# A change to a kernel

A Trainium2 kernel in raw Bass. Each change is traced through the code before it is run; then its result is given, and at the end why.

## The inputs

From the reference program:

~~~python
D_MODEL = 1024
BATCH = 1
SEQ = 256
DEPTH = 2
N_MIXERS = 2
N_RWKV_LAYERS = (DEPTH + 1) // 2
N_GMLP_LAYERS = DEPTH // 2
N_MEM = 256
RWKV_HEAD = 64
RWKV_HEADS = D_MODEL // RWKV_HEAD
LORA_DECAY = 64
LORA_AAA = 64
LORA_GATE = 160
GN_EPS = 64e-5
GMLP_CHUNK = 128
GMLP_WIDTH = 2 * D_MODEL
GMLP_GROUP_DIM = 128
GMLP_GROUPS = GMLP_WIDTH // GMLP_GROUP_DIM
XATTN_HEADS = 4
XATTN_HEAD_DIM = D_MODEL // XATTN_HEADS
D_FF = 2816
RMS_EPS = 1e-6
N_A_LAYERS = DEPTH // 2
N_B_LAYERS = DEPTH - N_A_LAYERS
A_HEADS = 8
A_KEY_DIM = 128
A_VAL_DIM = D_MODEL // A_HEADS
A_FORGET_DIM = A_HEADS * A_KEY_DIM
A_VAL_WIDTH = A_HEADS * A_VAL_DIM
A_IN_WIDTH = 2 * A_FORGET_DIM + 2 * A_VAL_WIDTH
A_CHUNK = 64
B_WINDOWS = (128, 512, 2048)
B_DILATIONS = (1, 4, 16)
B_GROUPS = 3
B_HEADS = 16
B_HEAD_DIM = D_MODEL // B_HEADS
B_QKV_WIDTH = B_GROUPS * B_HEADS * B_HEAD_DIM
B_BLOCK = 128
NUM_BUCKETS = 32
MAX_DISTANCE = 2048
EPS = 1e-6
_drawn_inputs = setup_inputs
def setup_inputs(seed=0):
    out = dict(first_inputs(seed))
    for name, value in second_inputs(seed + 1).items():
        if name != "x":
            out[name + "_2"] = value
    return out
def setup_inputs(seed=0):
    import zlib
    import numpy as np
    out = dict(_drawn_inputs(seed))
    spreads = {}
    factors = {'mem_norm': 4.624,
     'xattn_norm': 7.285,
     'rwkv_w1': 3.633,
     'rwkv_w2': 3.595,
     'rwkv_k_k': 2.846,
     'rwkv_ln_b': 6.795,
     'gmlp_v_norm': 5.664,
     'k_gain_2': 4.108,
     'b_q_gain_2': 3.857}
    for name, (base, spread) in spreads.items():
        noise = np.random.default_rng([zlib.crc32(name.encode()), seed]).standard_normal(out[name].shape)
        drawn = base * np.exp(spread * noise) if base else spread * noise
        out[name] = __import__('jax').numpy.asarray(drawn.astype(out[name].dtype))
    for name, factor in factors.items():
        out[name] = (out[name] * factor).astype(out[name].dtype)
    return out
~~~

## The kernel

This version passes the check below. Parts that the changes do not touch are left out, as marked.

~~~python
from contextlib import ExitStack
import math
import numpy as np
import concourse.bass as bass
from concourse import mybir
F32 = mybir.dt.float32
F32R = mybir.dt.float32r
I32 = mybir.dt.int32
ALU = mybir.AluOpType
ACT = mybir.ActivationFunctionType
AX = mybir.AxisListType
P = 128
T = 256
D = 1024
NC = D // P
F = 2816
FC = F // P
RING = 4
WIDE = FC // 2
# ... lines 20 to 28 left out
    def wait(self, eng, label):
        eng.wait_ge(self.sem, self.counts.get(label, 1))
class Stage:
    def __init__(self, name, tiles, per_tile, width):
        self.name, self.tiles, self.per_tile, self.width = name, tiles, per_tile, width
        self.slabs = tiles * per_tile
        self.iters = self.slabs // RING
        assert self.slabs % RING == 0
def pack_columns(names_and_widths):
    at, out = 0, {}
    for name, width in names_and_widths:
# ... lines 40 to 50 left out
COL, N_COLS = pack_columns(VECTORS)
# ... lines 52 to 54 left out
GROUPS = 3
# ... lines 56 to 93 left out
def plan(blocks):
    st = []
# ... lines 96 to 121 left out
    base, row = 0, {8: 0, WIDE: 0}
    for s in out:
        s.base, s.row = base, row[s.width]
# ... lines 125 to 131 left out
GAIN_OF = {"ffn0": "ffn1_norm0", "rwkv": "mix_norm0", "xattn0": "xattn_norm0", "ffn1": "ffn2_norm0",
# ... lines 133 to 135 left out
UNSPLIT = ("final_norm", "mix_norm0")
def run(eng, stage, body, between=None):
# ... lines 138 to 153 left out
class Resources:
    def __init__(self, nc, ctx, io, counts):
# ... lines 156 to 161 left out
        self.hi = sb("hi", [P, RING, WIDE * P], F32R)
        self.lo = sb("lo", [P, RING, WIDE * P], F32R)
# ... lines 164 to 172 left out
        self.base = -(-nc.sbuf_base // 64) * 64
# ... lines 174 to 190 left out
        self.bank = [ctx.enter_context(nc.psum_tensor(f"bank{b}", [P, 512], F32)) for b in range(8)]
# ... lines 192 to 194 left out
        self.lo_ready = sem("lo_ready")
        self.slab_used = sem("slab_used")
        self.banks_freed = sem("banks_freed")
# ... lines 198 to 215 left out
        self.act_done = Steps(sem("mixer_activations"), counts.setdefault("mixer_activations", {}))
        self.dve_done = Steps(sem("mixer_vectors"), counts.setdefault("mixer_vectors", {}))
        self.pool_done = Steps(sem("mixer_pool"), counts.setdefault("mixer_pool", {}))
        self.loads_before = 0
    def at(self, name, offset, shape, dt=F32):
# ... lines 221 to 226 left out
    def v1(self, name, c):
# ... lines 228 to 230 left out
class Shared:
# ... lines 232 to 238 left out
    def act_hi(self, act, s, q, width, turn):
        k, w = self.k, width * P
        if not width:
            return
        act.wait_ge(k.landed[q], 16 * (turn + 1))
        if not (isinstance(s, int) and s < RING):
            act.wait_ge(k.slab_used, s - (RING - 1))
        act.activation(k.hi[:, q, :w], k.raw[:, q, :w], ACT.Copy).then_inc(k.hi_ready, 1)
    def dve_lo(self, dve, s, q, width):
        k = self.k
        if not width:
            return
        w = width * P
        dve.wait_ge(k.hi_ready, s + 1)
        dve.tensor_tensor(k.lo[:, q, :w], k.raw[:, q, :w], k.hi[:, q, :w].bitcast(F32),
                          ALU.subtract).then_inc(k.lo_ready, 1)
    def sp_stage(self, sp, st):
        k = self.k
        src, w = (k.io["w8"], 8 * P) if st.width == 8 else (k.io["w11"], WIDE * P)
        def body(i, _):
            for q in range(RING):
                s = st.base + RING * i + q
                if not (isinstance(s, int) and s < RING):
                    sp.wait_ge(k.lo_ready, s - (RING - 1))
                sp.dma_start(k.raw[:, q, :w], src[bass.ds(st.row + RING * i + q, 1), :, :].rearrange(
                    "a p w -> p (a w)")).then_inc(k.landed[q], 16)
        first = 1 if st.base == 0 else 0
# ... lines 266 to 275 left out
    def pe_slab(self, pe, s, bank, moving, ready=None, chunks=range(NC), first=True, whole=True, spare=3):
        k, q = self.k, s % RING
        pe.wait_ge(k.lo_ready, s + 1)
        pe.wait_ge(k.banks_freed, RING + s + 1 - spare)
        out = bank[:, :T]
        for kc in chunks:
            if ready:
                ready(kc)
            xh, xl = moving(kc)
            wh, wl = (w[:, q, kc * P:(kc + 1) * P] for w in (k.hi, k.lo))
            last = kc == NC - 1
            pe.matmul(out, wh, xh, start=first and kc == 0, stop=False)
            pe.matmul(out, wh, xl, start=False, stop=False)
            mm = pe.matmul(out, wl, xh, start=False, stop=last)
        if whole:
            mm.then_inc(k.slab_used, 1)
    def keys_hi(self, act, c):
        k = self.k
        act.activation(k.Kh[:, c, :], k.X[:, c, :], ACT.Copy, scale=k.v1("kv_norm", c)).then_inc(k.kv_hi, 1)
    def keys_lo(self, dve, c):
        k = self.k
        dve.wait_ge(k.kv_hi, c + 1)
        dve.scalar_tensor_tensor(k.Kl[:, c, :], k.X[:, c, :], k.v1("kv_norm", c), k.Kh[:, c, :].bitcast(F32),
                                 ALU.mult, ALU.subtract).then_inc(k.kv_lo, 1)
    def act_stage(self, act, st, follow=None, between=None):
        k = self.k
        def body(i, ahead):
            for q in range(RING):
                if follow:
# ... lines 305 to 311 stand in the diff
                if chunks.start and middle:
                    middle()
                for q in range(2):
                    s, last = st.base + q, chunks.stop == st.width
                    if not last:
                        pe.wait_ge(k.lo_ready, s + 1)
                        pe.wait_ge(k.banks_freed, s + 1)
                    for kc in chunks:
                        ready(0, kc)
                        xh, xl = moving(0, kc)
                        wh, wl = (w[:, q, kc * P:(kc + 1) * P] for w in (k.hi, k.lo))
                        pe.matmul(k.bank[q][:, :T], wh, xh, start=kc == 0, stop=False)
                        pe.matmul(k.bank[q][:, :T], wh, xl, start=False, stop=False)
                        mm = pe.matmul(k.bank[q][:, :T], wl, xh, start=False, stop=last)
                    if last:
                        mm.then_inc(k.slab_used, 1)
        def body(i, skip=0):
            for q in range(skip, RING):
                s, kg = st.base + RING * i + q, q % st.per_tile
                pe.wait_ge(k.lo_ready, s + 1)
                if kg == 0:
                    pe.wait_ge(k.banks_freed, s + 1)
                out = k.bank[q - kg][:, :T]
                for kc in range(st.width):
                    if q < st.per_tile:
                        ready(kg, kc)
                    xh, xl = moving(kg, kc)
                    wh, wl = (w[:, q, kc * P:(kc + 1) * P] for w in (k.hi, k.lo))
                    first, last = kg == kc == 0, kg == st.per_tile - 1 and kc == st.width - 1
                    pe.matmul(out, wh, xh, start=first, stop=False)
# ... lines 342 to 352 stand in the diff
        elif after_first:
            first_pair(None if late else after_first)
            body(0, 2)
            if late:
                after_first()
            with pe.Fori(1, st.iters) as i:
                body(i)
        else:
            with pe.Fori(0, st.iters) as i:
                body(i)
    def pe_first_stage(self, pe, st, late=False):
        self.split_n["pe"] += NC
        self.pe_stage_h(pe, st, lambda: self.norm(pe, "pe"), late)
    def pe_stage_h(self, pe, st, after_first=None, late=False, rest=False):
        k, n = self.k, self.split_n["pe"] - NC
        self.pe_stage(pe, st, lambda kg, kc: (k.Hh[:, kc, :], k.Hl[:, kc, :]),
                      lambda kg, kc: pe.wait_ge(k.h_lo, n + kc + 1), after_first=after_first, late=late, rest=rest)
    def dve_project(self, dve, st, dest, scaled=True, before=None, between=None):
        k = self.k
        if scaled:
            dve.wait_ge(k.rstd_ready, self.norm_n["dve"])
        def body(i, ahead):
            for q in range(RING):
                s = st.base + RING * i + q
                dve.wait_ge(k.slab_used, s + 1)
                if before:
                    before(i, q)
                if scaled:
                    ins = dve.tensor_tensor(dest(i, q), k.bank[q][:, :T], k.R[:], ALU.mult)
                else:
                    ins = dve.tensor_copy(dest(i, q), k.bank[q][:, :T])
                ins.then_inc(k.banks_freed, 1)
                self.dve_lo(dve, s + RING, q, ahead)
        run(dve, st, body, between)
    def prep(self, eng, e, src, gain, c, split=True, square=True, wait=None):
        k = self.k
        ns, nq = self.split_n[e] + c, self.square_n[e] + c
        if e == "act":
            if wait:
                wait(c)
            if split:
                eng.activation(k.Hh[:, c, :], src[:, c, :], ACT.Copy, scale=k.v1(gain, c)).then_inc(k.h_hi, 1)
# ... lines 395 to 413 left out
    def prep_all(self, eng, e, src, gain, split=True, square=True, wait=None):
        for c in range(NC):
            self.prep(eng, e, src, gain, c, split, square, wait)
        self.prepped(e, split, square)
    def prepped(self, e, split=True, square=True):
        self.split_n[e] += NC * split
        self.square_n[e] += NC * square
    def act_resid(self, act, st, gain, keys=False):
        k, split = self.k, gain not in UNSPLIT
        for c in range(NC):
# ... lines 424 to 426 left out
            if gain:
                self.prep(act, "act", k.X, gain, c, split,
                          wait=lambda _: act.wait_ge(k.banks_freed, RING + s + st.per_tile))
# ... lines 430 to 437 left out
    def dve_resid(self, dve, st, coef, gain, keys=False):
        k, split = self.k, gain not in UNSPLIT
        late = st.per_tile == 1
        def prepare(c):
            dve.wait_ge(k.banks_freed, RING + st.base + (c + 1) * st.per_tile)
            self.prep(dve, "dve", k.X, gain, c, split)
        for c in range(NC):
            s = st.base + c * st.per_tile
            dve.wait_ge(k.slab_used, s + st.per_tile)
            dve.scalar_tensor_tensor(k.X[:, c, :], k.bank[s % RING][:, :T], coef, k.X[:, c, :],
                                     ALU.mult, ALU.add).then_inc(k.banks_freed, st.per_tile)
# ... lines 449 to 486 left out
class FeedForward:
    def __init__(self, sh, name, order, nxt, keys_next=False, keys_now=False):
        self.sh, self.k, self.n, self.next_gain = sh, sh.k, order, nxt
        self.keys_next, self.keys_now = keys_next, keys_now
        self.st_in, self.st_out = sh.stage[f"ffn_in{name[3]}"], sh.stage[f"ffn_out{name[3]}"]
    def pe(self, pe):
        sh, k = self.sh, self.k
        sh.pe_first_stage(pe, self.st_in, late=self.n == 0)
        done = 2 + FC * self.n
        sh.pe_stage(pe, self.st_out,
                    lambda kg, kc: (k.Ah[:, kg * WIDE + kc, :], k.Al[:, kg * WIDE + kc, :]),
                    lambda kg, kc: pe.wait_ge(k.al_ready, done + WIDE * kg + kc + 1))
    def act(self, act):
        sh, k, st = self.sh, self.k, self.st_in
# ... lines 501 to 503 left out
        def body(i, ahead):
            for j in range(2):
                m, s = 2 * i + j, st.base + RING * i + 2 * j
                g = FC * self.n + m
                turn = st.base // RING + i + 1
                act.wait_ge(k.gate_scaled, g + 1)
                act.wait_ge(k.a_ready, g + 1)
                act.activation(k.sgate[:, j, :], k.gate[:, j, :], ACT.Silu).then_inc(k.silu_done, 1)
                sh.act_hi(act, s + RING, 2 * j, ahead, turn)
                sh.act_hi(act, s + 1 + RING, 2 * j + 1, ahead, turn)
                act.wait_ge(k.a_ready, g + 3)
                act.activation(k.Ah[:, bass.ds(m, 1), :].rearrange("p a t -> p (a t)"), k.act32[:, j, :],
                               ACT.Copy).then_inc(k.ah_ready, 1)
        run(act, st, body)
        sh.act_resid(act, self.st_out, self.next_gain, self.keys_next)
    def dve(self, dve):
        sh, k, st = self.sh, self.k, self.st_in
# ... lines 521 to 525 left out
        def body(i, ahead):
            for j in range(2):
                m, s = 2 * i + j, st.base + RING * i + 2 * j
                g = FC * self.n + m
                dve.wait_ge(k.slab_used, s + 1)
                dve.wait_ge(k.silu_done, g + 1)
                dve.tensor_tensor(k.gate[:, j, :], k.bank[2 * j][:, :T], k.R[:], ALU.mult).then_inc(k.gate_scaled, 1)
                sh.dve_lo(dve, s + RING, 2 * j, ahead)
                dve.wait_ge(k.slab_used, s + 2)
                dve.wait_ge(k.a_ready, g + 1)
                dve.tensor_tensor(k.up[:, j, :], k.bank[2 * j + 1][:, :T], k.R[:], ALU.mult).then_inc(k.banks_freed, 2)
                dve.wait_ge(k.silu_done, g + 3)
                dve.wait_ge(k.banks_freed, RING + s + 2)
                dve.wait_ge(k.al_ready, g + 1)
                dve.tensor_tensor(k.act32[:, j, :], k.sgate[:, j, :], k.up[:, j, :], ALU.mult).then_inc(k.a_ready, 1)
                sh.dve_lo(dve, s + 1 + RING, 2 * j + 1, ahead)
                dve.wait_ge(k.ah_ready, g + 1)
                dve.wait_ge(k.a_ready, g + 3)
                dve.tensor_tensor(k.Al[:, bass.ds(m, 1), :].rearrange("p a t -> p (a t)"), k.act32[:, j, :],
                                  k.Ah[:, bass.ds(m, 1), :].rearrange("p a t -> p (a t)").bitcast(F32),
                                  ALU.subtract).then_inc(k.al_ready, 1)
        run(dve, st, body)
        sh.dve_resid(dve, self.st_out, 0.5, self.next_gain, self.keys_next)
class Memory:
    def __init__(self, sh):
        self.sh, self.k, self.st = sh, sh.k, sh.stage["mem_kv"]
# ... lines 552 to 554 left out
    def pe_half(self, pe, i):
        sh, k, n = self.sh, self.k, self.sh.split_n["pe"]
        s, half = i // 2, i % 2
        sh.pe_slab(pe, self.st.base + s, k.bank[s], lambda kc: (k.Hh[:, kc, :], k.Hl[:, kc, :]),
                   (lambda kc: pe.wait_ge(k.h_lo, n + kc + 1)) if s == 0 else None, chunks=range(4 * half, 4 * half + 4),
                   first=half == 0, whole=half == 1, spare=RING)
    def pe_rest(self, pe):
        sh = self.sh
        sh.split_n["pe"] += NC
        sh.pe_stage_h(pe, self.st, rest=True)
    def pe_values(self, pe):
        k = self.k
        for b in range(4):
            pe.wait_ge(k.banks_freed, RING + self.st.base + NC + 2 * b + 2)
            for j in range(4):
                c, half = 2 * b + j // 2, j % 2
                ins = pe.transpose(k.bank[4 + b][:, j * P:(j + 1) * P], self.VT[:, c, half * P:(half + 1) * P], k.ident)
            k.pe_done.done(ins, f"mem.vt{b}")
# ... lines 573 to 580 left out
        st = self.st
        self.sh.act_hi(act, st.base + s + RING, s % RING, st.width if s + RING < st.slabs else st.ahead, (st.base + s) // RING + 1)
    def dve_slab(self, dve, s):
        sh, k, st = self.sh, self.k, self.st
        at, q = st.base + s, s % RING
# ... lines 586 to 588 left out
        dve.wait_ge(k.slab_used, at + 1)
        dve.tensor_tensor(out, k.bank[q][:, :T], k.R[:], ALU.mult).then_inc(k.banks_freed, 1)
# ... lines 591 to 598 left out
class CrossAttention:
    HEADS, DH = 4, 256
    def __init__(self, sh, name, nxt):
        self.sh, self.k, self.name, self.next_gain = sh, sh.k, name, nxt
# ... lines 603 to 610 left out
        self.st = k.at(n + "st", a + 32 * KB, [P, 4, 4, 2])
    def pe(self, pe):
        sh, k, n = self.sh, self.k, self.name
        sh.pe_first_stage(pe, self.sq)
        def scores(h):
            pe.wait_ge(k.banks_freed, RING + self.sq.base + 2 * h + 2)
            if h == 0:
                pe.wait_ge(k.rstd_ready, sh.norm_n["pe"])
                k.act_done.wait(pe, "mem.v3")
# ... lines 620 to 656 left out
        sh, k, n = self.sh, self.k, self.name
# ... lines 658 to 681 left out
        sh, k, n = self.sh, self.k, self.name
# ... lines 683 to 709 left out
class GatedMlp:
    G = 16
    def __init__(self, sh, name, nxt):
        self.sh, self.k, self.next_gain = sh, sh.k, nxt
# ... lines 714 to 716 left out
        self.U, self.V = self.UV[:, :self.G, :], self.UV[:, self.G:, :]
# ... lines 718 to 731 left out
        sh, k, G = self.sh, self.k, self.G
# ... lines 733 to 763 left out
        sh, k, st = self.sh, self.k, self.uv
# ... lines 765 to 788 left out
    def dve(self, dve):
        sh, k, st = self.sh, self.k, self.uv
# ... lines 791 to 802 left out
        for b in range(8):
            k.pe_done.wait(dve, f"g.sv{b}")
            ps = k.bank[4 + b % 4][:].rearrange("p (g c t) -> p g c t", g=2, c=2)
            bs = self.BS[:, 2 * b:2 * b + 2, :].unsqueeze(2).broadcast_to([P, 2, 2, P])
# ... lines 807 to 820 left out
        self.sh, self.k, self.next_gain = sh, sh.k, nxt
# ... lines 822 to 836 left out
class Hgrn2:
    H = 8
    def __init__(self, sh, name, nxt):
        self.sh, self.k, self.next_gain = sh, sh.k, nxt
# ... lines 841 to 843 left out
        self.Q, self.CUM, self.K, self.V, self.G = (big(n, a + 8 * KB * j) for j, n in enumerate(("Q", "CUM", "K", "V", "G")))
# ... lines 845 to 853 left out
    def pe(self, pe):
        sh, k, H = self.sh, self.k, self.H
# ... lines 856 to 893 left out
        for b in range(4):
# ... lines 895 to 902 left out
            for j in range(2):
                h = 2 * b + j
                v0, v1 = self.VT[:, 0, h * P:(h + 1) * P], self.VT[:, 1, h * P:(h + 1) * P]
# ... lines 906 to 924 left out
    def act(self, act):
        sh, k, H = self.sh, self.k, self.H
# ... lines 927 to 931 left out
        def project(x, dst=None):
            st = sh.stage[f"hgrn_{x}"]
            def silu(i, q):
                act.wait_ge(k.banks_freed, RING + st.base + RING * i + q + 1)
                a = dst[:, bass.ds(RING * i + q, 1), :].rearrange("p a t -> p (a t)")
                act.activation(a, a, ACT.Silu).then_inc(k.proj_act, 1)
            sh.act_stage(act, st, silu if dst else None)
# ... lines 939 to 978 left out
    def dve(self, dve):
        sh, k, H, C = self.sh, self.k, self.H, self.C
# ... lines 981 to 994 left out
        def project(x, dst):
            sh.dve_project(dve, sh.stage[f"hgrn_{x}"],
                           lambda i, q: dst[:, bass.ds(RING * i + q, 1), :].rearrange("p a t -> p (a t)"))
# ... lines 998 to 1086 left out
class Dilated:
    ORDER = tuple((x, g) for x in "kqv" for g in range(GROUPS))
    def __init__(self, sh, name, nxt):
        self.sh, self.k, self.next_gain = sh, sh.k, nxt
        k, a = sh.k, sh.k.A0
        nc = k.nc
        self.base = sh.stage["dil_k0"].base
        self.so = sh.stage["dil_o"]
        self.K = [k.at(f"dK{z}", a + 3 * z * KB, [P, GROUPS, T]) for z in range(2)]
# ... lines 1096 to 1103 left out
        self.st = k.at("dst", a + 37 * KB, [P, 4, 2, 2])
# ... lines 1105 to 1124 left out
        sh, k = self.sh, self.k
# ... lines 1126 to 1130 left out
    def pe(self, pe):
        sh, k = self.sh, self.k
# ... lines 1133 to 1165 left out
        moving = lambda kc: (self.Oh[:, kc, :], self.Ol[:, kc, :])
        ready = lambda kc: k.dve_done.wait(pe, f"d.ol{kc}")
# ... lines 1168 to 1170 left out
        sh.pe_slab(pe, s, k.bank[0], moving, ready, chunks=range(last - 1), whole=False)
# ... lines 1172 to 1199 left out
    def pe_values(self, pe, c):
        k = self.k
        k.dve_done.wait(pe, f"d.v{c}")
        k.act_done.wait(pe, f"d.rq{c}")
        if c:
            k.dve_done.wait(pe, f"d.o{2 * c - 1}")
        if c >= 2:
            k.dve_done.wait(pe, f"d.ol{c - 2}")
        for half in range(2):
            for g in range(GROUPS):
                j = GROUPS * half + g
                out = k.bank[7][:, j * P:(j + 1) * P] if j < 4 else k.bank[3][:, (j - 4) * P:(j - 3) * P]
                ins = pe.transpose(out, self.VF[:, g, half * P:(half + 1) * P], k.ident)
        k.pe_done.done(ins, f"d.vt{c}")
# ... lines 1214 to 1250 left out
        for half in range(2):
# ... lines 1252 to 1257 left out
    def pe_heads(self, pe, c):
# ... lines 1259 to 1261 left out
        if c == NC - 1:
            k.dve_done.wait(pe, f"d.ol{c - 1}")
        for half in range(2):
# ... lines 1265 to 1267 left out
        sh, k = self.sh, self.k
# ... lines 1269 to 1340 left out
        k.act_done.done(act.activation(r, r, ACT.Exp, scale=-0.5), f"d.rq{c}")
    def act_values(self, act, c):
        k = self.k
        k.pe_done.wait(act, f"d.vt{c}")
        flat = self.VT[:].rearrange("p h g f -> p (h g f)")
# ... lines 1346 to 1350 left out
        for half in range(2):
# ... lines 1352 to 1368 left out
    def dve(self, dve):
        sh, k = self.sh, self.k
        d = lambda ins, label: k.dve_done.done(ins, label)
        kg, qg = (k.vec[:, COL[n]:COL[n] + GROUPS] for n in ("k_gain", "q_gain"))
        d(dve.scalar_tensor_tensor(self.GG[:], kg, HEAD ** -0.5, qg, ALU.mult, ALU.mult), "d.gg")
        for c in range(NC):
            z = c % 2
            for i, (x, g) in enumerate(self.ORDER):
# ... lines 1377 to 1379 left out
                dve.wait_ge(k.slab_used, s + 1)
# ... lines 1381 to 1387 left out
                ins.then_inc(k.banks_freed, 1)
                if g == GROUPS - 1:
                    dve.wait_ge(k.banks_freed, RING + s + 1)
# ... lines 1391 to 1433 left out
        for half in range(2):
# ... lines 1435 to 1444 left out
        for half in range(2):
# ... lines 1446 to 1453 left out
class Rwkv7:
# ... lines 1455 to 1457 left out
        self.sh, self.k, self.next_gain = sh, sh.k, nxt
        k = sh.k
        self.st = {x: sh.stage[f"rwkv_{x}"] for x in "rkvo"}
# ... lines 1461 to 1463 left out
        self.split = {"r": (big("Sah", 16, F32R), big("Sal", 24, F32R)), "v": (big("Sbh", 32, F32R), big("Sbl", 40, F32R))}
# ... lines 1465 to 1467 left out
        self.R, self.K, self.V, self.SIG, self.A, self.G = (big(n, kb) for n, kb in
            (("R", 72), ("K", 80), ("V", 48), ("SIG", 88), ("A", 96), ("G", 56)))
# ... lines 1470 to 1506 left out
    def pe(self, pe):
        sh, k, st = self.sh, self.k, self.st
        sh.norm(pe, "pe")
# ... lines 1510 to 1516 stand in the diff
        k.dve_done.wait(pe, "r.xw1")
# ... lines 1518 to 1524 left out
        for x, bank, cols in (("g", 7, slice(0, 128)), ("h", 4, slice(128, 160))):
# ... lines 1526 to 1543 left out
        for pair in range(4):
            n = 8 + pair
            k.act_done.wait(pe, f"r.l2{n - 4}")
            for j in range(2):
                out, f = k.bank[4 + pair][:, j * T:(j + 1) * T], slice((2 * pair + j) * P, (2 * pair + j + 1) * P)
# ... lines 1549 to 1561 stand in the diff
        sh.memory.pe_values(pe)
        sh.pe_stage(pe, st["o"], lambda kg, kc: (self.Oh[:, kc, :], self.Ol[:, kc, :]),
                    lambda kg, kc: k.dve_done.wait(pe, f"r.ol{kc}"))
    def pe_round(self, pe, n):
        steps = {}
        if 0 <= n < NC:
            steps.update(self.pe_invert(pe, n))
        if 0 <= n - 1 < NC:
            steps.update(self.pe_after(pe, n - 1))
# ... lines 1571 to 1585 stand in the diff
            if i == 0:
                k.dve_done.wait(pe, f"r.ct5{c}")
            if i == 4:
                k.act_done.wait(pe, f"r.x1{c}")
# ... lines 1590 to 1592 left out
            if i == 5:
                k.dve_done.wait(pe, f"r.gt{c}")
# ... lines 1595 to 1602 left out
    def pe_key_norm(self, pe, p):
        k = self.k
        k.act_done.wait(pe, f"r.sq{p}")
        if p >= 2:
            k.dve_done.wait(pe, f"r.g2a{p - 2}")
        elif p:
            k.dve_done.wait(pe, "r.max0")
        else:
            k.act_done.wait(pe, "r.l211")
        k.pe_done.done(pe.matmul(k.bank[7][:, :T], k.head_ones, self.SQ[:], start=True, stop=True), f"r.rb{p}")
    def pe_finish(self, pe, o):
        k = self.k
        def mean():
            k.act_done.wait(pe, f"r.y{o}")
            k.dve_done.wait(pe, f"r.ys{o}")
            if o + 2 < NC:
                k.dve_done.wait(pe, f"r.g1b{o + 2}")
# ... lines 1620 to 1622 left out
        def bs():
            k.dve_done.wait(pe, f"r.bp{o}")
            if o + 2 < NC:
                k.act_done.wait(pe, f"r.t1{o + 2}")
            k.pe_done.done(pe.matmul(k.bank[5][:, :T], k.head_ones, self.BP[:], start=True, stop=True), f"r.bs{o}")
        def var():
            k.act_done.wait(pe, f"r.ysq{o}")
            k.dve_done.wait(pe, f"r.ht{o}")
            k.pe_done.done(pe.matmul(k.bank[6][:, :T], k.head_ones, self.YSQ[:], start=True, stop=True), f"r.var{o}")
        return {"mean": mean, "bs": bs, "var": var}
    def pe_before(self, pe, c):
        k, z, AR = self.k, c % 2, self.ar(c)
        def l():
            if c >= 2:
                k.act_done.wait(pe, f"r.x1{c - 2}")
                k.act_done.wait(pe, f"r.y{c - 2}")
            else:
# ... lines 1640 to 1645 stand in the diff
                    ins = pe.matmul(k.bank[(2, 7)[e]][self.rows(i), hf * CHUNK:(hf + 1) * CHUNK], AR[f, hf, 0, i * CHUNK:(i + 1) * CHUNK],
                                    self.bk(c, 0)[f, at:at + CHUNK], start=True, stop=True, skip_group_check=True)
            k.pe_done.done(ins, f"r.l{c}")
        def gram(kind, banks, label):
            for hf in range(2):
                for e in range(2):
                    f = self.rows(e)
                    ins = pe.matmul(k.bank[banks[e]][:, hf * T:(hf + 1) * T], self.bk(c, kind)[f, hf * P:(hf + 1) * P],
                                    AR[f, hf, :, :].rearrange("p k t -> p (k t)"), start=True, stop=True)
# ... lines 1655 to 1661 stand in the diff
                k.dve_done.wait(pe, f"r.gt{c - 2}")
            elif c:
                k.dve_done.wait(pe, "r.g1b0")
            gram(0, (3, 4), f"r.g1{c}")
        def t1():
            if c >= 2:
# ... lines 1668 to 1673 stand in the diff
            k.pe_done.done(ins, f"r.t1{c}")
        def t2():
            if c >= 2:
# ... lines 1677 to 1682 stand in the diff
                    ins = pe.transpose(k.bank[6][:, o:o + P], self.bk(c, kind)[:, hf * P:(hf + 1) * P], k.ident)
            k.pe_done.done(ins, f"r.t2{c}")
        def g2():
            k.dve_done.wait(pe, f"r.l{c}")
            gram(1, (7, 2), f"r.g2{c}")
        return {"l": l, "g1": g1, "t1": t1, "t2": t2, "g2": g2}
# ... lines 1689 to 1695 left out
    def pe_invert(self, pe, c):
        k, z = self.k, c % 2
        D, DT, LN = self.D[z], self.DT[z], self.LN[z]
        steps = {}
        for lv in range(1, self.LEVELS + 1):
            a, b = self.level_banks(c, lv)
            def tiles(out, left, right):
                for u in range(4):
                    for i in range(2):
                        ins = pe.matmul(out[self.rows(i), u * 32:(u + 1) * 32], left(u, i), right(u, i),
                                        start=True, stop=True, skip_group_check=True)
# ... lines 1707 to 1712 stand in the diff
                else:
                    k.dve_done.wait(pe, f"r.cd{lv - 1}{c}")
# ... lines 1715 to 1730 left out
    def pe_after(self, pe, c):
        k, z, AR = self.k, c % 2, self.ar(c)
        AX, VT, BKT, LN, MQ = self.AX[z], self.VT[z], self.BKT[z], self.LN[z], self.MQ[z]
        nxt = c + 1 < NC
        half_of = {0: (0, 0), 1: (0, 2), 2: (1, 1)}
        def x1():
            k.dve_done.wait(pe, f"r.g2b{c + 1 if nxt else c}")
            if not nxt:
                k.act_done.wait(pe, f"r.x1{c - 1}")
            k.act_done.wait(pe, f"r.t1{c}")
# ... lines 1741 to 1747 left out
        def w():
            if nxt:
                k.dve_done.wait(pe, f"r.g1a{c + 1}")
            else:
                k.act_done.wait(pe, f"r.w{c - 1}")
            k.act_done.wait(pe, f"r.x1{c}")
# ... lines 1754 to 1760 left out
        def gt():
            k.act_done.wait(pe, f"r.w{c}")
            k.act_done.wait(pe, f"r.t2{c}")
            k.dve_done.wait(pe, f"r.yc{c - 1}" if c else "r.g1b1")
# ... lines 1765 to 1770 left out
        def u_():
            if c:
                k.dve_done.wait(pe, f"r.bv{c - 1}")
# ... lines 1774 to 1783 left out
        def zj(j):
            k.dve_done.wait(pe, f"r.u{c}" if j == 1 else f"r.z1{c}")
# ... lines 1786 to 1789 left out
        def ys():
            k.dve_done.wait(pe, f"r.z2{c}")
# ... lines 1792 to 1797 left out
        def ht():
# ... lines 1799 to 1807 left out
        def y():
            if c + 3 < NC:
                k.dve_done.wait(pe, f"r.max{c + 3}")
            elif nxt:
                k.dve_done.wait(pe, f"r.g2a{c + 1}")
# ... lines 1813 to 1822 left out
    def act(self, act):
        sh, k, st = self.sh, self.k, self.st
# ... lines 1825 to 1835 left out
        def split(x, src):
# ... lines 1837 to 1851 left out
        for n in range(12):
# ... lines 1853 to 1859 left out
            else:
                dst, b = (self.SIG, "w0") if kind == "w" else (self.A, "a0")
                for j in range(2):
                    c = 2 * pair + j
                    d(act.activation(dst[:, c, :], k.bank[4 + n % 4][:, j * T:(j + 1) * T], ACT.Sigmoid, bias=k.v1(b, c)), f"r.l2{n}")
        split("v", self.XV)
        act.preload_act_table_set("natural_log_exp_and_others")
        def first_keys():
# ... lines 1868 to 1877 stand in the diff
        for s in range(2, sh.memory.st.slabs):
            sh.memory.act_slab(act, s)
        sh.memory.act_values(act)
        sh.act_resid(act, st["o"], self.next_gain)
    def act_keys(self, act, p):
# ... lines 1883 to 1886 left out
        d(act.activation(self.SQ[:], self.K[:, p, :], ACT.Square, scale=k.v1("k_k", p)), f"r.sq{p}")
        d(act.activation(self.KN[:], self.K[:, p, :], ACT.Copy, scale=k.v1("k_k", p)), f"r.kn{p}")
        d(act.activation(self.TA[:], self.A[:, p, :], ACT.Identity, bias=self.OMA[:, p:p + 1], scale=k.v1("k_a", p)), f"r.ta{p}")
        d(act.activation(self.NA[:], self.A[:, p, :], ACT.Copy, scale=-1.0), f"r.na{p}")
    def act_round(self, act, n):
        k = self.k
        d = lambda ins, label: k.act_done.done(ins, label)
# ... lines 1894 to 1899 stand in the diff
        if n == NC - 1:
            k.pool_done.wait(act, f"r.B{NC - 1}")
        splits(0, 1)
        if after:
            k.pe_done.wait(act, f"r.x1{a}")
            d(act.activation(self.AX[a % 2][:, 1], k.bank[2][:, :T].rearrange("p (u f) -> p u f", u=4), ACT.Copy), f"r.x1{a}")
        if post:
            k.dve_done.wait(act, f"r.yc{o}")
# ... lines 1908 to 1915 left out
        if pre:
# ... lines 1917 to 1921 left out
            k.dve_done.wait(act, f"r.max{p}")
            d(act.activation(self.SS[:], self.SS[:], ACT.Ln), f"r.lnk{p}")
# ... lines 1924 to 1929 stand in the diff
            k.act_done.wait(act, f"r.lny{o}")
            d(act.activation(self.RS[:], self.RS[:], ACT.Exp, scale=-0.5), f"r.rs{o}")
# ... lines 1932 to 1941 left out
        if before:
            z = b % 2
# ... lines 1944 to 1951 stand in the diff
        if before:
            k.pe_done.wait(act, f"r.t2{b}")
# ... lines 1954 to 1959 stand in the diff
            k.dve_done.done(ins, label)
        def dw(ins, label):
# ... lines 1962 to 1965 left out
        def mixed(x, j, dst):
            for c in range(NC):
                d(dve.scalar_tensor_tensor(dst[:, c, :], self.DX[:, c, :], k.v1(f"mu{j}", c), self.H[:, c, :], ALU.mult, ALU.add),
# ... lines 1969 to 1982 left out
        def low(x, src):
            for half in range(2):
                sl = slice(4 * half, 4 * half + 4)
                k.act_done.wait(dve, f"r.{x}hi{half}")
                d(dve.tensor_tensor(self.split[x][1][:, sl, :], src[:, sl, :], self.split[x][0][:, sl, :].bitcast(F32), ALU.subtract), f"r.{x}lo")
        flat = lambda t: (lambda i, q: t[:, bass.ds(RING * i + q, 1), :].rearrange("p a t -> p (a t)"))
# ... lines 1989 to 1995 left out
        sh.dve_project(dve, st["r"], flat(self.R), scaled=False)
# ... lines 1997 to 1999 left out
        k.act_done.wait(dve, "r.vhi0")
        low("v", self.XV)
# ... lines 2002 to 2010 stand in the diff
        sh.dve_resid(dve, st["o"], 1.0, self.next_gain)
    def dve_round(self, dve, n):
        steps = {}
        if 0 <= n < NC:
            steps.update(self.dve_invert(dve, n))
        if 0 <= n - 1 < NC:
            steps.update(self.dve_after(dve, n - 1))
        if 0 <= n + 1 < NC:
            steps.update(self.dve_before(dve, n + 1))
        if n + 2 < NC:
            steps.update(self.dve_keys(dve, n + 2))
        if 0 <= n - 2 < NC:
            steps.update(self.dve_finish(dve, n - 2))
        if 0 <= n - 3 < NC:
            steps["ol"] = lambda: self.dve_low(dve, n - 3)
        mem = self.sh.memory
        if n == NC - 1:
            k = self.k
            k.pool_done.wait(dve, f"r.B{n}")
# ... lines 2030 to 2037 stand in the diff
            self.sh.prepped("dve")
        if n == NC:
            self.sh.norm_exp(dve, "dve")
# ... lines 2041 to 2046 stand in the diff
            if p:
# ... lines 2048 to 2052 left out
        def largest():
            k.pe_done.wait(dve, f"r.rb{p}")
            k.dve_done.done(dve.tensor_scalar(self.SS[:], k.bank[7][:, :T], 1e-24, None, ALU.max), f"r.max{p}")
        def kn():
# ... lines 2057 to 2059 left out
    def dve_finish(self, dve, o):
        k = self.k
        def yc():
            k.pe_done.wait(dve, f"r.mean{o}")
            if o:
                k.dve_done.wait(dve, f"r.ol{o - 1}")
# ... lines 2066 to 2068 left out
        def bv():
            k.pe_done.wait(dve, f"r.bs{o}")
            k.dve_done.done(dve.tensor_tensor(self.BV[:], k.bank[5][:, :T], self.V[:, o, :], ALU.mult), f"r.bv{o}")
        def yn():
            k.act_done.wait(dve, f"r.rs{o}")
            k.dve_done.done(dve.scalar_tensor_tensor(self.YC[:], self.YC[:], k.v1("ln_w", o), self.RS[:], ALU.mult, ALU.mult), f"r.yn{o}")
        def total():
            k.dve_done.wait(dve, f"r.yn{o}")
# ... lines 2077 to 2082 left out
    def dve_before(self, dve, c):
# ... lines 2084 to 2090 left out
        def gram(kind, e, bank):
            def step():
# ... lines 2093 to 2101 left out
    def dve_invert(self, dve, c):
        k, z = self.k, c % 2
        steps = {}
# ... lines 2105 to 2124 left out
    def dve_after(self, dve, c):
        k = self.k
        def gt():
            k.pe_done.wait(dve, f"r.gt{c}")
# ... lines 2129 to 2140 left out
        def ht():
            k.pe_done.wait(dve, f"r.ht{c}")
            r = self.ar(c)[:, :, 1, :]
            k.dve_done.done(dve.tensor_tensor(r, r, k.bank[6][:, :T].rearrange("p (h t) -> p h t", h=2), ALU.add), f"r.ht{c}")
        def ys():
            k.pe_done.wait(dve, f"r.ys{c}")
# ... lines 2147 to 2150 left out
        def bp():
            if c:
                k.pe_done.wait(dve, f"r.bs{c - 1}")
# ... lines 2154 to 2156 left out
    def pool(self, pool):
        sh, k, st = self.sh, self.k, self.st
        d = lambda ins, label: k.pool_done.done(ins, label)
        k.dve_done.wait(pool, "r.vlo")
# ... lines 2161 to 2174 left out
    def pool_round(self, pool, n):
# ... lines 2176 to 2180 left out
        def chunks(t):
            return t.rearrange("p (h i t) -> p h i t", h=2, i=2)
        if p < NC:
# ... lines 2184 to 2187 left out
            if p >= 2:
                k.pe_done.wait(pool, f"r.t2{p - 2}")
            if p >= 5:
                k.dve_done.wait(pool, f"r.yc{p - 5}")
# ... lines 2192 to 2198 left out
        if 0 <= b < NC:
            z = b % 2
            ident4 = bcast(self.DIAG[:, 2, :], 4)
            k.dve_done.wait(pool, f"r.g1b{b}")
# ... lines 2203 to 2227 left out
def program(nc, io, blocks, counts):
    with ExitStack() as ctx:
        k = Resources(nc, ctx, io, counts)
        sh = Shared(k, blocks)
        first = GAIN_OF[[b for b in blocks if b != "mem"][0]]
        st0 = sh.stages[0]
        memory = Memory(sh) if "mem" in blocks else None
        sh.memory = memory
        body = make_blocks(sh, blocks)
# ... lines 2237 to 2239 left out
        def _(sp):
# ... lines 2241 to 2252 left out
            sp.wait_ge(k.banks_freed, RING + sh.n_slabs)
# ... lines 2254 to 2282 left out
        def _(dve):
            dve.sem_inc(k.banks_freed, RING)
# ... lines 2285 to 2360 left out
    for st in plan(blocks)[0]:
# ... lines 2362 to 2370 left out
def extra_layout(out, a):
# ... lines 2372 to 2375 left out
    for x in "wag":
        w1 = a[f"rwkv_{x}1"][0]
# ... lines 2378 to 2397 left out
~~~

## The check

Each version is built for the chip and then run in the instruction-level simulator with its race detector on. The run must end, and the outputs must be finite and agree with the reference within bounds. A version can fail by a data race, a semaphore race, a deadlock, NaN or inf, wrong values, a read of memory that it has not written, or a refusal by the build. The simulator fills memory that was never written with NaN and refuses most reads of bytes that still belong to an earlier tile.

## Change 1, to the kernel above

~~~diff
--- before.py
+++ after.py
@@ -305,7 +305,7 @@
                     follow(i, q)
                 self.act_hi(act, st.base + RING * i + q + RING, q, ahead, st.base // RING + i + 1)
         run(act, st, body, between)
-    def pe_stage(self, pe, st, moving, ready, between=None, after_first=None, late=False, rest=False):
+    def pe_stage(self, pe, st, moving, ready, between=None, after_first=None, late=False, rest=False, chunks_first=False):
         k = self.k
         def first_pair(middle):
             for chunks in (range(st.width - 1), range(st.width - 1, st.width)):
@@ -342,11 +342,29 @@
                     pe.matmul(out, wh, xl, start=False, stop=False)
                     mm = pe.matmul(out, wl, xh, start=False, stop=last)
                 mm.then_inc(k.slab_used, 1)
+        def by_chunks():
+            for kc in range(st.width):
+                ready(0, kc)
+                for q in range(RING):
+                    if kc == 0:
+                        pe.wait_ge(k.lo_ready, st.base + q + 1)
+                        pe.wait_ge(k.banks_freed, st.base + q + 1)
+                    xh, xl = moving(0, kc)
+                    wh, wl = (w[:, q, kc * P:(kc + 1) * P] for w in (k.hi, k.lo))
+                    pe.matmul(k.bank[q][:, :T], wh, xh, start=kc == 0, stop=False)
+                    pe.matmul(k.bank[q][:, :T], wh, xl, start=False, stop=False)
+                    mm = pe.matmul(k.bank[q][:, :T], wl, xh, start=False, stop=kc == st.width - 1)
+                    if kc == st.width - 1:
+                        mm.then_inc(k.slab_used, 1)
         if between:
             assert st.iters == 2
             body(0)
             between()
             body(1)
+        elif chunks_first:
+            by_chunks()
+            with pe.Fori(1, st.iters) as i:
+                body(i)
         elif rest:
             with pe.Fori(1, st.iters) as i:
                 body(i)
@@ -1510,7 +1528,8 @@
         def project(x, between=None):
             hi, lo = self.split[x]
             sh.pe_stage(pe, st[x], lambda kg, kc: (hi[:, kc, :], lo[:, kc, :]),
-                        lambda kg, kc: k.dve_done.wait(pe, f"r.rlo{kc}" if x == "r" else f"r.{x}lo"), between)
+                        lambda kg, kc: k.dve_done.wait(pe, f"r.rlo{kc}" if x == "r" else f"r.{x}lo"), between,
+                        chunks_first=x == "r")
         project("r")
         pe.wait_ge(k.mixer_loads, self.loads)
         pe.wait_ge(k.rstd_ready, sh.norm_n["pe"])
@@ -1549,13 +1568,8 @@
                 pe.matmul(out, self.G2[:, 0, f], self.LG[:, 0, :], start=True, stop=False)
                 ins = pe.matmul(out, self.G2[:32, 1, f], self.LG[:32, 1, :], start=False, stop=True)
             k.pe_done.done(ins, f"r.l2{n}")
-        def first_gram():
-            self.pe_round(pe, -1)
-            k.dve_done.wait(pe, "r.g2b0")
-        project("k", lambda: self.pe_round(pe, -2))
-        project("v", first_gram)
-        pe.wait_ge(k.banks_freed, RING + st["v"].base + NC)
-        for n in range(NC + 2):
+        project("k")
+        for n in range(-2, NC + 2):
             self.pe_round(pe, n)
         sh.memory.pe_rest(pe)
         k.dve_done.wait(pe, f"r.yn{NC - 1}")
@@ -1571,15 +1585,38 @@
         if 0 <= n + 1 < NC:
             steps.update(self.pe_before(pe, n + 1))
         if n + 2 < NC:
-            steps["rb"] = lambda: self.pe_key_norm(pe, n + 2)
+            steps["rb0" if n == -2 else "rb"] = lambda: self.pe_key_norm(pe, n + 2)
         if 0 <= n - 2 < NC:
             steps.update(self.pe_finish(pe, n - 2))
         if n >= NC:
             steps.update(self.pe_memory(pe, n))
-        for step in ("e1", "x1", "mean", "bs", "c1", "m0", "w", "m1", "e2", "gt", "u", "rb", "m2", "c2", "z1", "m3", "var", "e3", "ht",
-                     "y", "c3", "m4", "z2", "g1", "m5", "e4", "ys", "l", "c4", "t1", "e5", "g2", "c5", "t2"):
+        steps.update(self.pe_values(pe, n))
+        for step in ("rb0", "v0", "v1", "e1", "v4", "x1", "mean", "bs", "c1", "v5a", "m0", "w", "m1", "e2", "gt", "u", "v5b", "rb", "v6a", "m2", "c2", "v6b", "z1", "m3",
+                     "var", "e3", "v7", "ht", "y", "c3", "m4", "z2", "g1", "v2", "m5", "e4", "ys", "l", "c4", "v3a", "t1", "e5", "g2",
+                     "v3b", "c5", "t2"):
             if step in steps:
                 steps[step]()
+    def pe_values(self, pe, n):
+        k, sh, base = self.k, self.sh, self.st["v"].base
+        hi, lo = self.split["v"]
+        banks = (0, 1, 0, 1, 2, 4, 6, 5)
+        free = {4: (k.dve_done, "r.g2b0"), 5: (k.dve_done, "r.g1b0"), 6: (k.act_done, "r.t20"), 7: (k.act_done, "r.t10")}
+        def part(s, half=None):
+            if half != 1 and s in free:
+                free[s][0].wait(pe, free[s][1])
+            if s == 0:
+                k.dve_done.wait(pe, "r.vlo")
+            chunks = range(NC) if half is None else range(4 * half, 4 * half + 4)
+            sh.pe_slab(pe, base + s, k.bank[banks[s]], lambda kc: (hi[:, kc, :], lo[:, kc, :]), chunks=chunks,
+                       first=half != 1, whole=half != 0, spare=2 if s in (2, 3) else RING)
+        if n == -2:
+            return {"v0": lambda: part(0), "v1": lambda: part(1)}
+        if n == -1:
+            return {"v2": lambda: part(2), "v3a": lambda: part(3, 0), "v3b": lambda: part(3, 1)}
+        if n == 0:
+            return {"v4": lambda: part(4), "v5a": lambda: part(5, 0), "v5b": lambda: part(5, 1), "v6a": lambda: part(6, 0),
+                    "v6b": lambda: part(6, 1), "v7": lambda: part(7)}
+        return {}
     def pe_memory(self, pe, n):
         k, sh, c = self.k, self.sh, NC - 1
         def half(i):
@@ -1640,6 +1677,8 @@
                 k.dve_done.wait(pe, f"r.max{c + 1}")
                 if c == 1:
                     k.dve_done.wait(pe, "r.g2b0")
+            if c == 1:
+                pe.wait_ge(k.banks_freed, RING + self.st["v"].base + 5)
             for hf in range(2):
                 for i, e in ((0, 0), (1, 1), (1, 0), (0, 1)):
                     f, at = self.rows(e), hf * P + i * CHUNK
@@ -1655,7 +1694,9 @@
             k.pe_done.done(ins, label)
         def g1():
             if c == 0:
-                pe.wait_ge(k.banks_freed, RING + self.st["v"].base + RING)
+                pe.wait_ge(k.banks_freed, RING + self.st["v"].base)
+            elif c == 1:
+                pe.wait_ge(k.banks_freed, RING + self.st["v"].base + 6)
             k.pool_done.wait(pe, f"r.B{c}")
             if c >= 2:
                 k.act_done.wait(pe, f"r.w{c - 2}")
@@ -1668,6 +1709,9 @@
                 k.dve_done.wait(pe, f"r.ys{c - 2}")
             elif c:
                 k.act_done.wait(pe, "r.t10")
+                pe.wait_ge(k.banks_freed, RING + self.st["v"].base + 8)
+            else:
+                pe.wait_ge(k.banks_freed, RING + self.st["v"].base + 1)
             for hf in range(2):
                 pe.transpose(k.bank[5][:, hf * P:(hf + 1) * P], AR[:, hf, 0, :], k.ident)
                 ins = pe.transpose(k.bank[5][:, (2 + hf) * P:(3 + hf) * P], self.V[:, c, hf * P:(hf + 1) * P], k.ident)
@@ -1677,6 +1721,7 @@
                 k.dve_done.wait(pe, f"r.ht{c - 2}")
             elif c:
                 k.act_done.wait(pe, "r.t20")
+                pe.wait_ge(k.banks_freed, RING + self.st["v"].base + 7)
             for kind in range(2):
                 for hf in range(2):
                     o = (2 * kind + hf) * P
@@ -1707,6 +1752,8 @@
                 return ins
             def e(lv=lv, a=a):
                 if lv == 1:
+                    if c == 0:
+                        pe.wait_ge(k.banks_freed, RING + self.st["v"].base + 4)
                     k.pool_done.wait(pe, f"r.d{c}")
                     if c:
                         k.dve_done.wait(pe, f"r.ct4{c - 1}")
@@ -1868,10 +1915,8 @@
             act.wait_ge(k.banks_freed, RING + st["k"].base + RING)
             k.dve_done.wait(act, "r.oma")
             self.act_keys(act, 0)
-            self.act_round(act, -2)
         sh.act_stage(act, st["k"], between=first_keys)
-        sh.act_stage(act, st["v"], between=lambda: self.act_round(act, -1))
-        for n in range(NC + 2):
+        for n in range(-2, NC + 2):
             self.act_round(act, n)
             if n == NC - 3:
                 act.dma_start(sh.memory.M[:], k.io["mem"]).then_inc(k.mem_loaded, 16)
@@ -1894,6 +1939,10 @@
         a, b, p, o = n - 1, n + 1, n + 2, n - 2
         after, before, pre, post = 0 <= a < NC, 0 <= b < NC, p < NC, 0 <= o < NC
         mem = self.sh.memory
+        def high(at, s):
+            if n == at:
+                base = self.st["v"].base
+                self.sh.act_hi(act, base + s + RING, s % RING, 8, (base + s) // RING + 1)
         def splits(*cs):
             for c in cs if n == NC - 1 else ():
                 mem.act_split(act, c)
@@ -1924,6 +1973,9 @@
             k.act_done.wait(act, f"r.lnk{p}")
             d(act.activation(self.SS[:], self.SS[:], ACT.Exp, scale=-0.5), f"r.rn{p}")
             d(act.activation(self.PT[:, p, :], self.PPX[:, :, CHUNK], ACT.Copy), f"r.pt{p}")
+        high(-2, 0)
+        high(0, 4)
+        high(0, 5)
         if post:
             k.pe_done.wait(act, f"r.var{o}")
             d(act.activation(self.RS[:], k.bank[6][:, :T], ACT.Ln, bias=k.col(C_GN_EPS), scale=1.0 / HEAD), f"r.lny{o}")
@@ -1944,8 +1996,12 @@
             k.pe_done.wait(act, f"r.t1{b}")
             d(act.activation(self.AX[z][:, 0], k.bank[5][:, :T].rearrange("p (u f) -> p u f", u=4), ACT.Copy), f"r.t1{b}")
             d(act.activation(self.VT[z][:], k.bank[5][:, T:].rearrange("p (h f) -> p h f", h=2), ACT.Copy), f"r.t1{b}")
+        high(-1, 2)
         if n >= -1 and p + 1 < NC or n == -2:
             self.act_keys(act, p + 1)
+        high(-2, 1)
+        high(0, 6)
+        high(0, 7)
         if post:
             k.pool_done.wait(act, f"r.yg{o}")
             d(act.activation(self.Oh[:, o, :], self.YC[:], ACT.Copy), f"r.oh{o}")
@@ -1954,6 +2010,7 @@
             src = k.bank[6][:].rearrange("p (k h f) -> p h k f", k=2, h=2)
             d(act.activation(self.BKT[z][:, 0:2, :, :], src, ACT.Copy, scale=k.col(LOW)), f"r.t2{b}")
             d(act.activation(self.BKT[z][:, 2, :, :], src[:, 0, :, :], ACT.Copy, scale=k.col(HIGH)), f"r.t2{b}")
+        high(-1, 3)
     def dve(self, dve):
         sh, k, st = self.sh, self.k, self.st
         def d(ins, label):
@@ -2002,9 +2059,8 @@
         k_a = k.vec[:, COL["k_a"]:COL["k_a"] + NC]
         d(dve.tensor_scalar(self.OMA[:], k_a, -1.0, 1.0, ALU.mult, ALU.add), "r.oma")
         k.act_done.wait(dve, "r.l27")
-        sh.dve_project(dve, st["k"], flat(self.K), scaled=False, between=lambda: self.dve_round(dve, -2))
-        sh.dve_project(dve, st["v"], flat(self.V), scaled=False, between=lambda: self.dve_round(dve, -1))
-        for n in range(NC + 3):
+        sh.dve_project(dve, st["k"], flat(self.K), scaled=False)
+        for n in range(-2, NC + 3):
             self.dve_round(dve, n)
         for s in range(4, sh.memory.st.slabs):
             sh.memory.dve_slab(dve, s)
@@ -2030,8 +2086,11 @@
             steps.update({f"m{c}": (lambda c=c: mem.dve_split(dve, c)) for c in range(NC)})
         if n == NC + 1:
             steps.update({"m1": lambda: mem.dve_slab(dve, 0), "m4": lambda: mem.dve_slab(dve, 1)})
-        for step in ("e1", "m0", "ol", "yc", "bv", "m1", "c1", "m2", "scan", "e2", "gt", "u", "max", "m3", "c2", "z1", "kn", "e3", "ht",
-                     "c3", "z2", "m4", "m5", "g1a", "g1b", "e4", "ys", "l", "c4", "yn", "m6", "e5", "sum", "g2a", "m7", "c5", "g2b", "bp"):
+        if -2 <= n <= 0:
+            for s in ((0, 1), (2, 3), (4, 5, 6, 7))[n + 2]:
+                steps[f"v{s}"], steps[f"w{s}"] = lambda s=s: self.dve_value(dve, s), lambda s=s: self.dve_next(dve, s)
+        for step in ("e1", "v4", "m0", "ol", "yc", "bv", "m1", "c1", "m2", "scan", "e2", "gt", "u", "v5", "max", "v0", "m3", "c2", "v6",
+                     "z1", "kn", "w0", "v1", "w1", "e3", "v7", "ht", "c3", "z2", "m4", "m5", "g1a", "g1b", "v2", "w4", "e4", "ys", "l", "w5", "c4", "w2", "v3", "w6", "w7", "yn", "m6", "e5", "sum", "g2a", "m7", "c5", "g2b", "bp"):
             if step in steps:
                 steps[step]()
         if n == NC - 1:
@@ -2041,6 +2100,12 @@
         if n == NC + 1:
             mem.dve_slab(dve, 2)
             mem.dve_slab(dve, 3)
+    def dve_value(self, dve, s):
+        k, at = self.k, self.st["v"].base + s
+        dve.wait_ge(k.slab_used, at + 1)
+        dve.tensor_copy(self.V[:, s, :], k.bank[(0, 1, 0, 1, 2, 4, 6, 5)[s]][:, :T]).then_inc(k.banks_freed, 1)
+    def dve_next(self, dve, s):
+        self.sh.dve_lo(dve, self.st["v"].base + s + RING, s % RING, 8)
     def dve_keys(self, dve, p):
         k = self.k
         def scan():
~~~

### Trace

1. Hunks in order.
 - `pe_stage` gains `chunks_first` and `by_chunks`: banks 0..3, `lo_ready`, `banks_freed`, `slab_used`.
 - `project("r")` uses it.
 - PE: the `project("v", ...)` stage is removed, rounds now run from -2, and `rb0` and the `v*` steps join the step list.
 - `Rwkv7.pe_values(pe, n)` is new: v slabs 0..7 on banks 0,1,0,1,2,4,6,5.
 - Added `banks_freed` waits in `l`, `g1`, `t1`, `t2` and `e`.
 - ACT: the v `act_stage` is removed, `high(at, s)` issues the slab splits, and rounds run from -2.
 - DVE: the v `dve_project` is removed, `v{s}` and `w{s}` enter the step dict, the step list grows, and `dve_value` and `dve_next` are new.

2. `by_chunks`. At kc = 0 the four banks take `start=True`, each in its own bank, so no zero region overlaps another group's. Slab q waits `lo_ready >= base+q+1` and `banks_freed >= base+q+1`, the same counts as in `first_pair`. At kc = 7 each slab increments `slab_used` in the order q = 0..3. The rest follows from `Fori(1, iters)`. Can `ready(0, kc)` before the slab waits deadlock? It waits `r.rlo{kc}`. Its producer on the vector queue is in left-out lines. The printed `dve_project(dve, st["r"], ...)` follows those lines, so nothing printed makes the wait circular.

3. Which increments does the removed v stage owe? `dve_project` gave, for each of 8 slabs, one `banks_freed` and one `self.dve_lo(dve, s + RING, q, ahead)`, hence one `lo_ready`. `act_stage` gave one `hi_ready` per slab. With B = `st["v"].base`, those cover the hi and lo halves of slabs B+4..B+11. Slabs B..B+3 are still split during the k stage.

4. `hi_ready`. `high` calls in issue order:
 - Round -2: s = 0, then 1.
 - Round -1: s = 2, then 3.
 - Round 0: s = 4, 5, then 6, 7.
 That is eight calls for slabs B+4..B+11, in order. `turn` is `(B+s)//RING+1`. For s = 3 with B a multiple of 4 it is B/4+1, which matches slab B+7's landing. This count closes.

5. `banks_freed`. `dve_value` for v0 and v1, then v2 and v3, then v4..v7: all eight names are in the vector list, in rising order within each round. This closes: after v_s the count is RING+B+s+1.

6. PE's v steps: v0, v1 | v2, v3a, v3b | v4, v5a, v5b, v6a, v6b, v7. All are in the PE list, with `slab_used` rising once per slab.
 - v0 with spare 4 waits `banks_freed >= B+1`, meaning k's slab B-4 has left bank 0.
 - v2 with spare 2 waits RING+B+1, so v0 has been read out of bank 0.
 - v3 waits RING+B+2, so bank 1 is free.
 - v4 on bank 2 waits `r.g2b0`, v5 on bank 4 waits `r.g1b0`, v6 on bank 6 `r.t20`, v7 on bank 5 `r.t10`: each is the reader of that bank's previous content.
 - In the other direction, `l` c=1 waits count B+5 (v4), `g1` c=1 waits B+6 (v5), `t2` waits B+7 (v6), `t1` waits B+8 (v7).
 - The level-1 `e` with c=0 waits B+4. The banks from `level_banks` are in left-out lines.

7. `lo_ready`. The dict gets `w{s}` for s in (0,1), (2,3), (4,5,6,7). The vector list is walked in order, with only the v and w names picked out: v4, v5, v0, v6, w0, v1, w1, v7, v2, w4, w5, w2, v3, w6, w7. The names w0, w1, w2, w4, w5, w6 and w7 are present. Is w3 somewhere else? The list runs `"w5", "c4", "w2", "v3", "w6", "w7", "yn"`. No `"w3"` stands in it, and `if step in steps: steps[step]()` runs only listed names. After the loop come `norm_exp` and `mem.dve_slab`. The only caller of `dve_next` is the lambda under that key, and the method is new, so the unchanged left-out lines cannot call it. Slab B+7's `dve_lo` is therefore never issued.

8. Consequence, by hand. Before round -2 `lo_ready` reaches B+4 from the k stage. w0 gives B+5, w1 B+6, w2 B+7.
 - Round -2: PE v0 and v1 need B+1 and B+2, so they pass. DVE runs scan, max, v0, kn, w0, v1, w1. w0 waits `hi_ready >= B+5`, from `high(-2,0)`, which needs `slab_used >= B+1`: met.
 - Round -1: PE issues rb, g1, v2, l, v3a, t1, g2, v3b, t2. DVE issues scan, max, kn, g1a, g1b, v2, l, w2, v3, g2a, g2b. PE `g2` waits `r.l0`, and DVE's l precedes w2. w2 waits hi B+7 from `high(-1,2)`, behind ACT's read of t1, and PE's `t1` does not wait for w2. v3 follows from v3b. No cycle is visible here.
 - Round 0: PE v4 needs `lo_ready >= B+5`, v5 B+6, v6 B+7: available. PE v7 needs B+8 through `pe.wait_ge(k.lo_ready, s + 1)` with s = B+7.

9. Could w4 supply B+8 instead, letting v7 run on a stale `lo[:, 3]` and making wrong values the failure? w4 comes after v7 in the vector list. DVE's v7 starts with `dve.wait_ge(k.slab_used, at + 1)`, that is B+8, and only PE's v7 gives that increment. PE v7 waits for `lo_ready` B+8, whose next source is w4, queued behind DVE v7. The circle is closed: PE holds at v7 and DVE holds at v7. Only `dve_lo` increments `lo_ready` in the printed code.

10. Does another engine break the circle? ACT's `high(0,7)` waits `slab_used >= B+8` and stalls. SP's load of slab B+11 waits `lo_ready >= B+8` and stalls. Neither increments `lo_ready`.

11. Is something met earlier? `t1` for c=0 reads `self.V[:, 0]` after `banks_freed >= RING+B+1`, so V chunk 0 is written. `rb0` runs on bank 7, which k does not use, after `r.sq0` and `r.l211`. `g1` c=0 waits RING+B, so all k slabs are out of banks 0..3 before banks 3 and 4 are written, and `l` on banks 2 and 7 comes after it on the in-order queue. The new matmuls and copies use operand kinds already present, PSUM to SBUF on DVE. No earlier data race shows in the printed lines.

12. Weighing. The missing `"w3"` entry leaves `lo_ready` at B+7, and round 0's v7 on PE and on DVE wait on each other on every schedule. Forecast: the run should stop in a deadlock before any output is compared.

Verdict before the run: it deadlocks (chance of passing: 2 in 100).

### Result

The version deadlocked.

~~~text
DeadlockException: Deadlock detected!
simulate(): machine quiescent with 26 timeline(s) still parked — deadlock:
  core 0 I-11633: parked on SemWait { wait: SyncWait { sync_type: semaphore, id: 105, ant_name: Some("lo_ready"), wait_mode: sem_ge_imm, wait_value: Some(84), wait_reg: None }, receive_overhead_ns: 12 }
  core 0 I-2043: parked on SemWait { wait: SyncWait { sync_type: semaphore, id: 137, ant_name: Some("mixer_vectors"), wait_mode: sem_ge_imm, wait_value: Some(114), wait_reg: None }, receive_overhead_ns: 35 }
  core 0 I-22169: parked on SemWait { wait: SyncWait { sync_type: semaphore, id: 105, ant_name: Some("lo_ready"), wait_mode: sem_ge_reg, wait_value: None, wait_reg: Some("SP_tmp_481") }, receive_overhead_ns: 0 }
  core 0 I-2619: parked on SemWait { wait: SyncWait { sync_type: semaphore, id: 135, ant_name: Some("mixer_products"), wait_mode: sem_ge_imm, wait_value: Some(38), wait_reg: None }, receive_overhead_ns: 8 }
[cut]
~~~

## Trying a fix

Steps 7 to 9 hold: the vector list lacks "w3". The cut message's immediate `lo_ready` wait for 84 fits PE v7's B+8, giving B = 76. The repair must issue that split in round -1, after v3; placing it behind "g2b" makes no Gram copy wait for it.

~~~diff
--- before.py
+++ after.py
@@ -2091,5 +2091,5 @@
                 steps[f"v{s}"], steps[f"w{s}"] = lambda s=s: self.dve_value(dve, s), lambda s=s: self.dve_next(dve, s)
         for step in ("e1", "v4", "m0", "ol", "yc", "bv", "m1", "c1", "m2", "scan", "e2", "gt", "u", "v5", "max", "v0", "m3", "c2", "v6",
-                     "z1", "kn", "w0", "v1", "w1", "e3", "v7", "ht", "c3", "z2", "m4", "m5", "g1a", "g1b", "v2", "w4", "e4", "ys", "l", "w5", "c4", "w2", "v3", "w6", "w7", "yn", "m6", "e5", "sum", "g2a", "m7", "c5", "g2b", "bp"):
+                     "z1", "kn", "w0", "v1", "w1", "e3", "v7", "ht", "c3", "z2", "m4", "m5", "g1a", "g1b", "v2", "w4", "e4", "ys", "l", "w5", "c4", "w2", "v3", "w6", "w7", "yn", "m6", "e5", "sum", "g2a", "m7", "c5", "g2b", "w3", "bp"):
             if step in steps:
                 steps[step]()
~~~

With "w3" listed, round -1 raises `lo_ready` to B+8 before round 0, so PE v7 can start and w4 to w7 split the right slabs. Its `hi_ready` wait needs `high(-1, 3)`, last in the scalar round, which needs v3b and PE's t2; no printed wait there needs w3. The left-out level banks and the interleaved v halves could still hide a race that the deadlock concealed, but the pass is the likelier outcome. Chance of passing: 85 in 100.

The patched version passed the check.

The pass confirms that the missing `"w3"` was the whole fault here, and in this run neither risk of the forecast, the left-out level banks or the v halves, showed a race. The patch cures it: each v slab again gets its `dve_lo`, and nothing of the change is given up. The "must" of the try is too strict: the printed code asks only that the split come after w2, so that `lo_ready` counts the slabs in order, and before DVE's v7 of round 0. Another place, such as one between `"v3"` and `"g2a"`, might also serve, but was not run; nor was the patched version run on a chip.

## Why change 1 failed

The rule comes from the code: a `wait_ge` whose last increment is never issued never ends. Before the change, the loop of `dve_project` issued `dve_lo` beside every copy of a v slab, so no list of names could leave one out. The Trainium skill's page on debugging hangs names unsatisfiable semaphore waits as a cause, so a chip would hang too (not run).

The trace in hindsight. The forecast of the deadlock was right; step 7 decided it, and step 9 closed the circle.

Step 6 is false in its counts: "`l` c=1 waits count B+5 (v4)" and the B+6, B+7, B+8 and B+4 after it. The code adds RING, so they are RING+B+5, +6, +7, +8 and +4, agreeing with step 5.

Step 10 is false: "ACT's `high(0,7)` waits `slab_used >= B+8` and stalls". ACT first waits for `r.t11`, which the tensor engine issues after v7, so `high(0,7)` is not reached; its first wait would in any case be `landed`.

Step 2 on `r.rlo` and step 6 on `level_banks` rested on left-out lines. The patched version passes, so those doubts are settled for the simulator.

To carry over. When a stage's loop is broken into named steps run from an ordered list, check that every name put into the dict stands in the list, and count the semaphore increments of the removed loop against those still issued.
